# A change to a kernel

A Trainium2 kernel in raw Bass. Each change is traced through the code before it is run; then its result is given, and at the end why.

## The inputs

From the reference program:

~~~python
D_MODEL = 1024
BATCH = 1
SEQ = 512
DEPTH = 1
DEC_BATCH = 8
DEC_SEQ = 8
PAST_LEN = 4096
PAGE_SIZE = 128
N_META = 16
D_LRU = 1024
LRU_BLOCKS = 16
LRU_BW = D_LRU // LRU_BLOCKS
LRU_CONV = 4
LRU_C = 8.0
ML_HEADS = 4
D_ML = 1024
ML_DH = D_ML // ML_HEADS
MLSTM_CHUNK = 64
D_FF = 2816
FFN_CONV = 3
N_IN = D_LRU + 4 * D_ML + 2 * ML_HEADS + 2 * D_MODEL
EPS = 1e-6
kernel_name = "hawk_mlstm_parallel_gated_convffn_step"
~~~

The reference program's inputs, by name, type and shape:

~~~text
x_prompt: float32 [1, 512, 1024]
x_sample: float32 [8, 8, 1024]
state_lru_conv: float32 [1, 8, 3, 1024]
state_lru_h: float32 [1, 8, 1024]
state_mlstm_C: float32 [1, 8, 4, 256, 256]
state_mlstm_n: float32 [1, 8, 4, 256]
state_mlstm_m: float32 [1, 8, 4]
state_ffn_conv: float32 [1, 8, 2, 5632]
meta_tokens: float32 [16, 1024]
norm1_g: float32 [1, 1024]
w_in: float32 [1, 1024, 7176]
b_in: float32 [1, 7176]
lru_conv_w: float32 [1, 4, 1024]
lru_conv_b: float32 [1, 1024]
lru_w_r: float32 [1, 16, 64, 64]
lru_b_r: float32 [1, 1024]
lru_w_i: float32 [1, 16, 64, 64]
lru_b_i: float32 [1, 1024]
lru_lambda: float32 [1, 1024]
mlstm_head_g: float32 [1, 1024]
w_branch_a: float32 [1, 1024, 1024]
w_branch_b: float32 [1, 1024, 1024]
w_out: float32 [1, 1024, 1024]
norm2_g: float32 [1, 1024]
w_up: float32 [1, 1024, 5632]
ffn_conv_w: float32 [1, 3, 5632]
ffn_conv_b: float32 [1, 5632]
w_down: float32 [1, 2816, 1024]
final_g: float32 [1024]
~~~

## The kernel

This version passes the check below. Parts that the changes do not touch are left out, as marked.

~~~python
import numpy as np
import concourse.bass as bass
from concourse import mybir
from contextlib import ExitStack
F32 = mybir.dt.float32
F32R = mybir.dt.float32r
ALU = mybir.AluOpType
ACT = mybir.ActivationFunctionType
AX = mybir.AxisListType
ds = bass.ds
D = 1024
P = 128
KT = D // P
SEQ, META = 512, 16
TP = SEQ + META
NB, LS = 8, 8
T = TP + NB * LS
HALF = T // 2
M0 = META - 2
BEGIN = 512 - HALF
TD = T - META
TT = -(-T // P)
# ... lines 23 to 28 left out
UPT = 2 * FF // P
HK = FF // P // 2
# ... lines 31 to 43 left out
C_NS, C_FCB, C_FG = 256, 320, 364
# ... lines 45 to 56 left out
B_HALF = 2 * HK + 8
B_END = B_FFN + 2 * B_HALF
# ... lines 59 to 66 left out
SPLIT = 2 * P
GATE_W = 32 + HEADS
def job(n):
    f, part = n % 8, n // 8
    return (f, 0, SPLIT) if part == 0 else (f, SPLIT, T)
PARTS = (1, 2, 0, 3)
# ... lines 73 to 104 left out
TW = TT * P
# ... lines 106 to 116 left out
T_FIN = T_FFN + 2 * B_HALF
FC_SET = P // 18
FC = -(-UPT // FC_SET)
TB = 4 * T
SLOT = 4 * HK * P
# ... lines 122 to 127 left out
def ffn_tile(h, idx):
    return T_FFN + B_HALF * h + idx
def ffn_bank(n):
    h, idx = divmod(n, B_HALF)
# ... lines 132 to 140 left out
class Chain:
    def __init__(self, eng, sem):
        self.eng, self.sem, self.base, self.n = eng, sem, 0, 0
# ... lines 144 to 152 left out
    def loop(self, first, last, per, body):
        start = self.n
        with self.eng.Fori(first, last) as i:
# ... lines 156 to 158 left out
            assert self.n == per, (self.n, per)
# ... lines 160 to 169 left out
def hybrid_layer(nc, a, o):
    w_in, b_in = a["w_in"][0], a["b_in"][0]
    ctx = ExitStack()
    with ctx:
        base = 16512
        def sb(name, shape, off, dt=F32):
            return nc.alloc_sbuf_tensor_at(name, shape, dt, offset=base + off)
        def sem(name):
            return ctx.enter_context(nc.semaphore(name))
        o_a = 6 * SLOT
        o_c = o_a + 16 * TB
        o_b = o_c + 8 * TB
        o_h = o_b + 8 * TB
        o_p = o_h + 85568
# ... lines 184 to 188 left out
        xh = sb("xh", [P, 8, T], o_a, F32R)
        xl = sb("xl", [P, 8, T], o_a + 8 * TB, F32R)
# ... lines 191 to 198 left out
        x_tok = sb("x_tok", [P, TT, D], o_h)
        rrow = sb("rms_row", [P, T], o_h + 4 * D * TT)
        SB = 6 * TB + 10272 + 384
        assert 4 * D * TT + TB <= SB
        def head_slot(name, shape, off):
            return [sb(f"{name}{s}", shape, o_h + SB * s + off) for s in range(2)]
        q = head_slot("q", [P, 2, T], 0)
        k = head_slot("k", [P, 2, TW], 2 * TB)
        so = head_slot("sig_o", [P, 2, T], 2 * TB + 8 * TW)
        kt = head_slot("k_tok", [P, TT, DH], 4 * TB + 8 * TW)
        vt = head_slot("v_tok", [P, TT, VW], 4 * TB + 8 * TW + 5120)
        r = o_h + 2 * SB
        rows = sb("rows", [P, NROW, P], r)
        u = sb("u", [P, 8, UW], o_h + SB)
        hh = sb("hh", [P, 8, T], o_h + SB, F32R)
        bd = [sb("lru_w_r", [P, 8, P], o_h + SB + 32 * UW), sb("lru_w_i", [P, 8, P], o_p + 512 * NROW + 1024)]
# ... lines 215 to 218 left out
        th = [sb("lru_tanh0", [P, UN], o_b + 6 * TB), sb("lru_tanh1", [P, UN], r + 40 * UN)]
        us = [sb("uc_swapped0", [P, UN], o_h + 2 * TB + 8 * TW), sb("uc_swapped1", [P, UN], o_h)]
# ... lines 221 to 225 left out
        cs = sb("c_sample", [P, 4, 2, DH], r + 2 * TB)
        cp0 = sb("c_prompt0", [P, 2, VW], r + 2 * TB + 8192)
        e1 = r + 2 * TB + 10272
        wt1 = sb("w_t1", [P, TW], e1 + TB)
        nt = sb("num_tok", [P, TT, VW], e1 + TB + 4 * TW)
        assert 2 * TB + 10272 + TB + 4 * TW + 4 * TT * VW <= 25152
        qz = sb("q_padded", [P, 2, NB, 32], r + 25152)
        vf = sb("v_feat", [P, 2, TW], r + 27200)
        ebcs = [sb("e_int0", [P, T], r + 32320), sb("e_int1", [P, T], e1)]
        assert 32320 + TB + 2 * SB <= 85568
        late = sb("c_late", [P, 2, 2, DH], o_h + 8 * TB)
# ... lines 237 to 250 left out
        gbs = sb("sig_gb", [P, 8, T], o_h)
        mh = sb("mh", [P, 8, T], o_h + SB, F32R)
        ml = sb("ml", [P, 8, T], o_h + SB + 8 * TB, F32R)
        xsq = sb("x_sq", [P, 2, T], o_c)
        rbc = sb("rstd", [P, T], o_c + 2 * TB)
        fout = sb("f_out", [18 * FC_SET, FC, P], o_c + 3 * TB)
        gh = sb("gh", [P, HK, TD], o_h, F32R)
        gl = sb("gl", [P, HK, TD], o_h + HK * TB, F32R)
        r = o_h + 2 * HK * TB
# ... lines 260 to 263 left out
        pr = sb("product", [P, TD], o_c + 3 * TB + 8 * D)
        whi3 = sb("whi_third", [P, HK * P], o_p - 2 * SLOT, F32R)
        wlo3 = sb("wlo_third", [P, HK * P], o_p - SLOT, F32R)
        assert r + 72 * UPT <= o_p - 2 * SLOT
        gate_in_w = stage[:, 0, D + 296:D + 296 + 8 * KT].rearrange("p (k c) -> p k c", c=8)
        ghi, glo = whi3[:, 0:KT * GATE_W], wlo3[:, 0:KT * GATE_W]
        def gate_columns(ap):
            return bass.AP(ap.tensor, ap.offset, [ap.ap[0], [GATE_W, KT], [32, 2], [1, HEADS]])
        def ffn_weight(i):
            if i % 3 == 0:
# ... lines 274 to 280 stand in the diff
        r = o_p + 512 * NROW
        ident = sb("ident", [P, P], r)
        ones = sb("ones", [P, P], r + 512)
        wt = [sb("w_t0", [P, TW], r + 1024), wt1]
        gq = sb("gate_rows", [P, TW], r + 1024 + 4 * TW)
        r += 1024 + 8 * TW
        nst = sb("n_state", [P, NS, 8], r)
# ... lines 288 to 301 left out
        adram = nc.dram_tensor("decay_rows", [HEADS, TW], F32, kind="Internal").ap()
# ... lines 303 to 317 left out
        def of(z, t0=0, t1=T):
            return z[:, BEGIN + t0:BEGIN + t1]
        def of_first(z, t0=0, t1=T):
            return z[:, SPLIT + t0:SPLIT + t1]
        def ring_bank(n):
            return ring[:, n % 4 // 2, n % 2]
        def halves(m0):
            return (m0, HALF), (HALF, T)
# ... lines 326 to 329 left out
        def ffn_out(n):
            s = ffn_bank(n)
            return wide[(T_FFN + s) % 2] if s < 2 else bank2(s - 2)
# ... lines 333 to 335 left out
        CUT = 2 * P
        w_loaded = [sem("w_loaded0"), sem("w_loaded1")]
        w_hi, w_lo = sem("w_hi"), sem("w_lo")
        tile_done, tile_evicted = sem("tile_done"), sem("tile_evicted")
# ... lines 340 to 374 left out
        sq_sum = sem("sq_sum")
        xsq_done, ssum_done, x2_hi, x2_lo, frms, rbc_done = (
            sem("xsq_done"), sem("ssum_done"), sem("x2_hi"), sem("x2_lo"),
            sem("frms"), sem("rbc_done"))
        gate_conv, gelu_done, prod_done, g_hi, g_lo = (
            sem("gate_conv"), sem("gelu_done"), sem("prod_done"), sem("g_hi"), sem("g_lo"))
        fin_sq, fin_acc, fin_gain, fin_first, fin_last, fin_sum, fin_root, fin_rms, fin_turned = (
# ... lines 382 to 387 stand in the diff
        def aview(ap):
            return ap.rearrange("(r c) -> r c", c=P)
        block = ctx.enter_context(nc.Block())
        @block.sync
        def _(sp):
            def kview(w, kt_):
                return w.rearrange("(k p) m -> p k m", p=P)
# ... lines 395 to 407 left out
            def load_tile(dst, sems, i):
                if i == 0:
                    sp.dma_start(dst[0:META, 0], meta).then_inc(sems[0], 16)
                    sp.dma_start(dst[META:P, 0], xp[0:P - META]).then_inc(sems[0], 16)
                elif i < TT - 1:
                    sp.dma_start(dst[:, i], xp[P * i - META:P * i - META + P]).then_inc(sems[i], 16)
# ... lines 414 to 451 left out
            def head_col(n):
                h, part, j = n // 8, PARTS[n % 8 // 2], n % 2
                return D * (1 + part) + DH * h + P * j
# ... lines 455 to 492 left out
            def c_load(h, idx):
# ... lines 494 to 497 left out
                if h + 1 < HEADS and idx >= 6:
                    sp.wait_ge(tile_done, TILES["ltok", h + 1] + 1)
# ... lines 500 to 505 left out
            def spread_load(h):
# ... lines 507 to 509 left out
                sp.dma_start(wt[s][:, :], adram[h:h + 1, :].to_broadcast([P, TW])).then_inc(a_in[s], 16)
# ... lines 511 to 520 left out
            sp.wait_ge(tile_done, T_WA + 8)
# ... lines 522 to 576 left out
            for h in range(2):
                b0 = B_FFN + B_HALF * h
# ... lines 579 to 609 left out
            for i in range(TT):
                sp.wait_ge(y_act, i + 1)
                sp.wait_ge(y_dve, i + 1)
                if i == 0:
                    sp.dma_start(yp[0:P - META], y[META:P, 0]).then_inc(y_out, 16)
                elif i < TT - 1:
                    sp.dma_start(yp[P * i - META:P * i - META + P], y[:, i]).then_inc(y_out, 16)
# ... lines 617 to 623 left out
        def _(pool):
# ... lines 625 to 659 left out
            def xn_low(n):
                f, t0, t1 = job(n)
                pool.wait_ge(xn_hi, n + 1)
                pool.tensor_tensor(xl[:, f, t0:t1], xn_full[n % 4][:, 0:t1 - t0], xh[:, f, t0:t1].bitcast(F32),
# ... lines 664 to 685 left out
            for i in range(2 * B_HALF):
                b, n = B_FFN + i, D if i % B_HALF < 2 * HK else HK * P
                w_, l_ = ffn_weight(i)
                pool.wait_ge(w_hi, b + 1)
                pool.tensor_tensor(l_[:, 0:n], stage[:, b % 2, 0:n], w_[:, 0:n].bitcast(F32), ALU.subtract
                                   ).then_inc(w_lo, 1)
        @block.scalar
        def _(act):
            st = Chain(act, act_step)
            def hi(b, slot, n, t, loaded):
                act.wait_ge(w_loaded[slot], loaded)
                if t is not None:
                    act.wait_ge(tile_done, t)
                act.activation(whi[:, slot, 0:n], stage[:, slot, 0:n], ACT.Copy).then_inc(w_hi, 1)
# ... lines 700 to 703 left out
            def evict(t, out, in_, func, **kw_):
                act.wait_ge(tile_evicted, t)
                act.wait_ge(tile_done, t + 1)
# ... lines 707 to 726 left out
            def rms_of(i):
# ... lines 728 to 730 left out
                act.activation(rms[0:n, i:i + 1], ss[0:n, i:i + 1], ACT.Sqrt, scale=1.0 / D,
                               bias=eps[0:n]).then_inc(rms_done, 1)
            def raw_copy(n):
                f, t0, t1 = job(n)
                act.wait_ge(tile_done, T_XN + n + 1)
                act.activation(x_raw[:, f, t0:t1], ring_bank(n)[:, 0:t1 - t0], ACT.Copy).then_inc(raw_done, 1)
            def row_copy(part):
                t0, t1 = (0, SPLIT) if part == 0 else (SPLIT, T)
                act.wait_ge(rb_psum, part + 1)
                act.activation(rrow[:, t0:t1], bank[:, 3 - part, 0:t1 - t0], ACT.Copy).then_inc(rb_ready, 1)
            def xn_high(n):
                f, t0, t1 = job(n)
                act.wait_ge(tile_evicted, T_XN + n + 1)
                act.activation(xh[:, f, t0:t1], xn_full[n % 4][:, 0:t1 - t0], ACT.Copy).then_inc(xn_hi, 1)
            def columns(t, m0, m1):
                act.wait_ge(tile_done, t + 1)
# ... lines 747 to 755 left out
            act.wait_ge(tile_done, T_COLS + 1)
# ... lines 757 to 760 left out
            row_copy(0)
# ... lines 762 to 765 left out
                raw_copy(n + 4)
            act.wait_ge(gate_w_in, 16)
            act.wait_ge(const_done, 2)
            act.activation(gate_columns(ghi), gate_in_w.rearrange("p k (g h) -> p k g h", h=HEADS), ACT.Copy
                           ).then_inc(w_hi, 1)
            square_tile(4)
            rms_of(4)
            rms_of(3)
# ... lines 774 to 783 stand in the diff
            xn_high(7)
            raw_copy(10)
            raw_copy(11)
            for n in range(8, 12):
                xn_high(n)
                raw_copy(n + 4)
            for n in range(12, XN):
                xn_high(n)
            hi(2, 0, D, None, loads_of(2))
# ... lines 793 to 797 left out
            act.wait_ge(tile_done, t + 1)
# ... lines 799 to 802 left out
            act.activation(lam[0], lam[0], ACT.Exp, scale=-1.0).then_inc(lam_exp, 1)
            def hu(ap):
                return ap.rearrange("p (h t) -> p h t", h=2)
            def lru_sigmoids(p):
# ... lines 807 to 817 left out
                st(act.activation(th[p % 2][:, :], rg[:, :], ACT.Tanh, scale=negc[:, p:p + 1]))
            def lru_decay(p):
                act.activation(u[:, p, 0:UN], rg[:, :], ACT.Exp, scale=negc[:, p:p + 1]).then_inc(lru_exp, 1)
            def lru_root(p):
                act.wait_ge(lru_q, p + 1)
                act.activation(th[p % 2][:, :], th[p % 2][:, :], ACT.Sqrt, scale=-1.0).then_inc(lru_sq, 1)
# ... lines 824 to 829 left out
            def lru_period(g):
# ... lines 831 to 833 left out
                if g == LRU_EXP[7]:
                    act.wait_ge(gate_abs, 1)
                    act.activation(gs[:, 2, :], gs[:, 2, :], ACT.Exp, scale=-1.0).then_inc(gate_exp, 1)
# ... lines 837 to 845 left out
            def evict_u(g):
# ... lines 847 to 849 left out
                act.wait_ge(tile_done, t + 1)
                st(act.activation(u[:, g, U0:US], of(z, 0, TP), ACT.Identity, bias=bias))
                act.wait_ge(tile_evicted, t)
                act.activation(u[:, g, US:UW].rearrange("p (b l) -> p b l", l=UGR)[:, :, LW - 1:],
                               of(z, TP).rearrange("p (b l) -> p b l", l=LS), ACT.Identity, bias=bias
                               ).then_inc(tile_evicted, 1)
            def main_hi(g):
                b = B_U + g + 2
                hi(b, b % 2, D, main_tile(g) + 1, loads_of(b))
            def project_hi(n):
                b, t = B_HEAD + n, TILES["proj", n // 8, n % 8]
                hi(b + 1, (b + 1) % 2, D, t, loads_of(b + 1))
            def project(n):
                h, part, j = n // 8, PARTS[n % 8 // 2], n % 2
                t, s = TILES["proj", h, n % 8], h % 2
                z = wide[proj_slot(h, n % 8)]
                if h == HEADS:
# ... lines 867 to 869 left out
                    evict(t, gbs[:, jj, M0:], of(z, M0), ACT.Sigmoid, bias=cols[:, C_BGB + jj:C_BGB + jj + 1])
                    return
                dst = (q[s], k[s], vf, so[s])[part]
                bias = cols[:, C_BIN + 8 * (part + 1) + 2 * h + j:][:, 0:1]
                if part == 1 + 1 and h >= 2:
                    act.wait_ge(c_out[6 + j], 16 * (h - 1))
                if part in (1, 2):
                    act.wait_ge(tile_evicted, t)
                    act.wait_ge(tile_done, t + 1)
                    st(act.activation(dst[:, j, 0:T], of(z), ACT.Identity, bias=bias))
                    st.wait()
                    act.activation(late_pairs(dst[:, j, N0:TW]), grouped(of(z, N0), PAIR),
                                   ACT.Identity, bias=bias).then_inc(tile_evicted, 1)
                elif part == 0:
                    evict(t, dst[:, j, M0:], of(z, M0), ACT.Identity, scale=1.0 / 16, bias=qb[:, 2 * h + j:2 * h + j + 1])
                else:
                    evict(t, dst[:, j, M0:], of(z, M0), ACT.Sigmoid, bias=bias)
# ... lines 887 to 889 left out
            def v_tokens(h):
# ... lines 891 to 893 left out
                if h:
                    evict(TILES["vtok", h], dst, src, ACT.Copy)
                    act.wait_ge(tile_done, t + 1)
                else:
                    act.wait_ge(tile_done, t + 1)
# ... lines 899 to 910 left out
            for g in range(31):
# ... lines 912 to 917 left out
                elif g < 16:
# ... lines 919 to 921 left out
                    evict(t, merged[:, f, M0:], of(wide[t % 2], M0), ACT.Sigmoid, bias=cols[:, C_BGA + f:C_BGA + f + 1])
# ... lines 923 to 933 left out
            act.activation(guard, bank[:, 3, 0:4 * TT], ACT.Exp, scale=-1.0).then_inc(guard_ready, 1)
# ... lines 935 to 966 left out
            act.wait_ge(tile_done, T_WB)
# ... lines 968 to 970 left out
            hi(B_WB + 1, (B_WB + 1) % 2, D, T_WB, loads_of(B_WB + 1))
            def wb_pair(i):
                for j in range(2):
                    f = 2 * i + j
                    if not isinstance(i, int) or f:
                        hi(B_WB + f + 1, (B_WB + j + 1) % 2, D, T_WB + f, 16 * i + loads_of(B_WB + j + 1))
# ... lines 977 to 985 left out
            def ffn_hi(i):
                b, n = B_FFN + i, D if i % B_HALF < 2 * HK else HK * P
                act.wait_ge(w_loaded[b % 2], loads_of(b))
                if i:
                    act.wait_ge(tile_done, T_FFN + i - 2)
                act.activation(ffn_weight(i)[0][:, 0:n], stage[:, b % 2, 0:n], ACT.Copy).then_inc(w_hi, 1)
            def out_pair(i, final=False):
                for j in range(2):
# ... lines 994 to 997 left out
                    else:
                        hi(b + 1, (B_OUT + j + 1) % 2, D, t, 16 * i + loads_of(B_OUT + j + 1))
# ... lines 1000 to 1002 left out
                    act.activation(flat(xh[:, ds(f, 1), M0:]), flat(resid[:, ds(f, 1), M0:]), ACT.Copy,
                                   scale=cols[:, ds(f + C_N2, 1)]).then_inc(x2_hi, 1)
# ... lines 1005 to 1008 left out
            def rms_root():
                act.wait_ge(ssum_done, 1)
                act.activation(rbc[:, M0:], of(bank2(0), M0), ACT.Sqrt, scale=1.0 / D, bias=eps).then_inc(frms, 1)
            rms_root()
            ffn_hi(2)
            for h in range(2):
                i0 = B_HALF * h
# ... lines 1016 to 1018 left out
                def product_hi(k_):
                    act.wait_ge(prod_done, HK * h + k_ + 1)
                    act.activation(gh[:, k_], pr[:, :], ACT.Copy).then_inc(g_hi, 1)
# ... lines 1022 to 1032 left out
                if h == 0:
                    for i in range(2 * HK + 3, B_HALF + 2):
                        ffn_hi(i)
                else:
                    def square(m):
                        act.wait_ge(tile_evicted, ffn_tile(1, 2 * HK + m) + 1)
                        if m >= 3:
                            act.wait_ge(fin_acc, m - 2)
                        act.activation((facc if m == 0 else fsq[1 + m % 2])[:, META:T], resid[:, m, META:], ACT.Square
                                       ).then_inc(fin_sq, 1)
                        act.wait_ge(fin_sq, m + 1)
                        act.activation(resid[:, m, META:], resid[:, m, META:], ACT.Copy,
                                       scale=cols[:, C_FG + m:C_FG + m + 1]).then_inc(fin_gain, 1)
# ... lines 1046 to 1054 left out
                    st.wait()
                    act.activation(fout[0:rest, full], bank2(0)[0:rest, P * full:P * full + P], ACT.Copy
                                   ).then_inc(fc_evicted, 1)
                    square(2)
                    ffn_hi(i0 + 2 * HK + 6)
                    square(3)
                    ffn_hi(i0 + 2 * HK + 7)
                    for m in range(4, 7):
# ... lines 1063 to 1084 stand in the diff
            stt, ts, tt, cpy = dve.scalar_tensor_tensor, dve.tensor_scalar, dve.tensor_tensor, dve.tensor_copy
            def mul_add(out, in0, scalar, in1, op0=ALU.mult, op1=ALU.add):
                return stt(out=out, in0=in0, scalar=scalar, in1=in1, op0=op0, op1=op1)
            def square_tile(i, count):
                n = P if i < TT - 1 else LAST
                dve.wait_ge(x_in[i], 16 if i < TT - 1 else 32)
                dve.wait_ge(const_done, 2)
                if count:
# ... lines 1093 to 1100 left out
            def xn_scaled(n):
                f, t0, t1 = job(n)
                dve.wait_ge(rb_ready, n // 8 + 1)
                dve.wait_ge(raw_done, n + 1)
                if 4 <= n < 12:
                    dve.wait_ge(xn_lo, n - 3)
                elif n >= 12:
                    dve.wait_ge(xn_lo_b, n - 11)
                mul_add(xn_full[n % 4][:, 0:t1 - t0], ring_bank(n)[:, 0:t1 - t0], cols[:, C_N1 + f:C_N1 + f + 1],
                        rrow[:, t0:t1], ALU.mult, ALU.mult).then_inc(tile_evicted, 1)
            def xn_low(n):
                f, t0, t1 = job(n)
                dve.wait_ge(xn_hi, n + 1)
                tt(xl[:, f, t0:t1], xn_full[n % 4][:, 0:t1 - t0], xh[:, f, t0:t1].bitcast(F32), ALU.subtract
                   ).then_inc(xn_lo_b, 1)
            st.link(dve.memset(bd[0][:, :, :], 0.0))
            dve.memset(bd[1][:, :, :], 0.0).then_inc(bd_zero, 1)
            dve.wait_ge(const_done, 2)
            rms_diag(0, 1)
            square_tile(1, 0)
            rms_diag(1, 2)
            dve.wait_ge(tile_evicted, T_XN)
            for n in range(4):
# ... lines 1124 to 1138 stand in the diff
            xn_scaled(11)
            for n in range(10, 14):
                xn_low(n)
                xn_scaled(n + 2)
            for n in (14, 15):
                xn_low(n)
            st(dve.memset(u[:, :, 0:LW - 1], 0.0))
            def log1p_first(y, z, z2, p):
                st.link(ts(z, y, 2.0, None, ALU.add))
# ... lines 1148 to 1151 left out
            def log1p_terms(z2, p, m0, m1):
                for m in range(m0, m1, -1):
                    st.link(mul_add(p, p, 1.0 / (2 * m + 1), z2, ALU.add, ALU.mult))
            def log1p_rest(y, z, z2, p, m0=LSE_TERMS - 1):
                log1p_terms(z2, p, m0, 0)
                st.link(mul_add(p, p, 1.0, z, ALU.add, ALU.mult))
# ... lines 1158 to 1165 left out
            def lru_rates():
# ... lines 1167 to 1172 left out
                st.link(tt(lam[4], lam[4], lam[1], ALU.add))
                ts(negc, lam[4], -LRU_C, None, ALU.mult).then_inc(negc_ready, 1)
                st(cpy(nst[:, 1:NS, :], cols[:, C_NS:C_NS + 64].rearrange("p (b n) -> p b n", n=8)))
            def conv(f):
# ... lines 1177 to 1182 left out
                st.link(ts(uc[:, f], u[:, f, 0:UN], w[0], cols[:, C_CB + f:C_CB + f + 1], ALU.mult, ALU.add))
# ... lines 1184 to 1191 left out
            def lru_square(p):
# ... lines 1193 to 1199 left out
                mul_add(t_[:, :], rg[:, :], 1.0, t_[:, :], ALU.add, ALU.mult).then_inc(lru_q, 1)
            def lru_scan(p):
# ... lines 1202 to 1207 left out
                dve.tensor_tensor_scan(out=x, data0=a_, data1=i_[:, :], initial=0.0, op0=ALU.mult, op1=ALU.add
# ... lines 1209 to 1222 left out
            def gates_abs():
                dve.wait_ge(tile_evicted, T_GATE + 1)
                st.link(ts(f_, f_, gbias[:, 1:2], None, ALU.add))
# ... lines 1226 to 1233 left out
            def gates_max():
                st.link(cpy(yy, f_))
                st.link(cpy(s3, ig))
                st.link(tt(first(s4), first(f_), mst, ALU.add))
                st.link(tt(first(s3), first(s4), first(ig), ALU.max))
                st.link(dve.memset(first(yy), NEG))
                st.link(dve.tensor_tensor_scan(out=s4, data0=yy, data1=s3, initial=0.0, op0=ALU.add, op1=ALU.max))
            def gates_sum():
# ... lines 1242 to 1244 left out
                st.link(dve.tensor_tensor_scan(out=s3, data0=yy, data1=f_, initial=0.0, op0=ALU.mult, op1=ALU.add))
            def gates_rows():
                A, M, Bc = yy, s4, s3
                st(dve.memset(gq[0:96 + HEADS, TP + PAIR:TW], 0.0))
# ... lines 1249 to 1251 left out
                st(cpy(late_pairs(gq[0:HEADS, N0:TW]), grouped(A[:, N0:T], PAIR)))
                st(tt(gq[32:32 + HEADS, 0:N0], ig[:, 0:N0], Bc[:, 0:N0], ALU.subtract))
                st(tt(late_pairs(gq[32:32 + HEADS, N0:TW]), grouped(ig[:, N0:T], PAIR), grouped(Bc[:, N0:T], PAIR),
                      ALU.subtract))
                st(cpy(gq[96:96 + HEADS, 0:N0], M[:, 0:N0]))
                st(cpy(late_pairs(gq[96:96 + HEADS, N0:TW]), grouped(M[:, N0:T], PAIR)))
            def gates_inter():
                A, M = yy, s4
                st(cpy(gq[64:64 + HEADS, 0:P], A[:, 0:P]))
                for c in range(1, TT):
                    e = P * c + (P if c < 4 else TAIL)
                    st(ts(gq[64:64 + HEADS, P * c:e], A[:, P * c:e], M[:, P * c - 1:P * c], None, ALU.add))
                st(tt(gq[64:64 + HEADS, sam].rearrange("p (b l) -> p b l", l=LS),
                      A[:, sam].rearrange("p (b l) -> p b l", l=LS),
                      mst.rearrange("p (b o) -> p b o", o=1).to_broadcast([HEADS, NB, LS]), ALU.add))
# ... lines 1267 to 1272 left out
            def evict_wa(f):
                t = T_WA + f
                dve.wait_ge(tile_done, t + 1)
                dve.wait_ge(tile_evicted, t)
                tt(merged[:, f, M0:], of(wide[t % 2], M0), merged[:, f, M0:], ALU.mult).then_inc(tile_evicted, 1)
# ... lines 1278 to 1317 left out
            def mask_add(h):
# ... lines 1319 to 1321 left out
                st(tt(w4, w4, mask[:, 0:1, :].to_broadcast([P, 4, P]), ALU.add))
                w5 = wt[s][:, P * 4:TW]
                tt(w5, w5, mask[:, 1, :], ALU.add).then_inc(masked, 1)
# ... lines 1325 to 1334 left out
            for h in range(HEADS):
# ... lines 1336 to 1360 left out
                for c in range(TT):
# ... lines 1362 to 1398 left out
                    for p in range(2):
                        at = PAIR + LS * p + LS - 1
                        st.link(dve.tensor_reduce(wsum[:, p:p + 1], w[:, at:P:2 * PAIR], axis=AX.X, op=ALU.add))
# ... lines 1402 to 1407 left out
                    st(tt(nall.rearrange("p (j b) i -> p j b i", b=2), ntmp.rearrange("p (j b) i -> p j b i", b=2),
                          NU(n).rearrange("p (i j b) -> p j b i", i=2, j=4)[:, :, 2:4, :], ALU.add))
# ... lines 1410 to 1420 left out
                    mul_add(rtok, nss, 1.0 / DH, ng, ALU.mult, ALU.add).then_inc(var_done, 1)
# ... lines 1422 to 1432 left out
                    for j in range(2):
# ... lines 1434 to 1440 left out
                        mul_add(grouped(hb[:, f, N0:T], PAIR), late_pairs(bank2(j)[:, N0:TW]), gcol,
# ... lines 1442 to 1448 left out
            def wb_pair(i):
                for j in range(2):
                    f, t = 2 * i + j, T_WB + 2 * i + j
                    g_, m_ = gbs[:, ds(f, 1), M0:], merged[:, ds(f, 1), M0:]
                    dve.wait_ge(tile_done, t + 1)
                    dve.wait_ge(tile_evicted, t)
                    tt(flat(g_), of(wide[(T_WB + j) % 2], M0), flat(g_), ALU.mult).then_inc(tile_evicted, 1)
                    dve.wait_ge(tile_evicted, t + 1)
                    tt(flat(m_), flat(m_), flat(g_), ALU.add).then_inc(m_done, 1)
# ... lines 1458 to 1467 left out
            def out_pair(i):
                for j in range(2):
                    f, t = 2 * i + j, T_OUT + 2 * i + j
                    r_ = resid[:, ds(f, 1), M0:]
                    dve.wait_ge(tile_done, t + 1)
                    tt(flat(r_), of(wide[(T_OUT + j) % 2], M0), flat(r_), ALU.add).then_inc(tile_evicted, 1)
# ... lines 1474 to 1478 left out
                    st(tt(rbc[:, M0:], rbc[:, M0:], xsq[:, j, M0:], ALU.add))
# ... lines 1480 to 1486 left out
            def accumulate(m):
                dve.wait_ge(fin_sq, m + 1)
                if m > 1:
                    dve.wait_ge(fin_acc, m - 1)
                tt(facc[:, META:T], facc[:, META:T], fsq[1 + m % 2][:, META:T], ALU.add).then_inc(fin_acc, 1)
            hist = cols[:, C_FC:C_FC + P * NB].rearrange("p (b c) -> p b c", c=P)
            for h in range(2):
                def evict_up(k_, j):
                    idx = 2 * k_ + j
                    t, ft = ffn_tile(h, idx), k_ + HK * h + UPT // 2 * j
                    z, U = ffn_out(B_HALF * h + idx), up[:, j]
                    dve.wait_ge(tile_done, t + 1)
                    st(tt(grouped(U[:, US0:UW_F - UG], UG)[:, :, FW - 1:], grouped(of(z, TP), LS),
                          grouped(rbc[:, TP:T], LS), ALU.mult))
                    tt(U[:, 0:US0], of(z, M0, TP), rbc[:, M0:TP], ALU.mult).then_inc(tile_evicted, 1)
# ... lines 1502 to 1506 left out
                def conv(k_, j):
# ... lines 1508 to 1511 left out
                    st.link(ts(c_, U[:, 0:CV_N], w[0], bias, ALU.mult, ALU.add))
# ... lines 1513 to 1526 left out
                def product_lo(k_):
                    dve.wait_ge(g_hi, HK * h + k_ + 1)
                    tt(gl[:, k_], pr[:, :], gh[:, k_].bitcast(F32), ALU.subtract).then_inc(g_lo, 1)
                if h:
                    dve.wait_ge(tile_done, T_FFN + B_HALF)
# ... lines 1532 to 1544 left out
                for m in range(8):
                    t, r_, z = ffn_tile(h, 2 * HK + m), resid[:, m, META:], ffn_out(B_HALF * h + 2 * HK + m)
                    if h and m == 7:
                        break
                    dve.wait_ge(tile_done, t + 1)
                    tt(r_, of(z, META), r_, ALU.add).then_inc(tile_evicted, 1)
                    if h and m == 0:
                        for b_ in (facc, fsq[2], f7):
                            st(dve.memset(b_[:, 0:META], 0.0))
                            st(dve.memset(b_[:, T:TW], 0.0))
                        st.wait()
# ... lines 1556 to 1582 stand in the diff
                if not isinstance(t, int) or t >= 2:
                    pe.wait_ge(tile_evicted, t - 1)
            def split_product(z, slot, kn, xh_, xl_, wait_k=None, ks=None, weight=None, m0=0):
                wh, wl = weight or (whi[:, slot], wlo[:, slot])
                for kk in ks or range(kn):
                    if wait_k:
                        wait_k(kk)
                    for m, (w, x) in enumerate(((wh, xh_), (wh, xl_), (wl, xh_))):
                        for t0, t1 in halves(m0):
                            last = pe.matmul(of(z, t0, t1), w[:, kk * P:kk * P + P], x[:, kk, t0:t1],
                                             start=kk == 0 and m == 0, stop=kk == kn - 1 and m == 2)
                return last
            def gemm(b, t, bslot, tslot, kn, xh_, xl_, wait_k=None, m0=M0, free=None):
# ... lines 1596 to 1600 left out
                split_product(wide[tslot], bslot, kn, xh_, xl_, wait_k, m0=m0).then_inc(tile_done, 1)
            pe.wait_ge(const_done, 2)
            pe.wait_ge(n1_in, 16)
            pe.transpose(ring_bank(3)[:, 0:8], rows[0:8, 0, :], ident[0:8, 0:8]).then_inc(tile_done, 1)
            def row_transposes(t, m0, m1):
# ... lines 1606 to 1608 left out
                last.then_inc(tile_done, 1)
            def turn(n, tiles):
                f, t0, t1 = job(n)
                for i in tiles:
                    m = P if i < TT - 1 else LAST
                    pe.wait_ge(x_in[i], 32 if i in (0, TT - 1) else 16)
                    last = pe.transpose(ring_bank(n)[:, P * i - t0:P * i - t0 + m], x_tok[0:m, i, P * f:P * f + P],
                                        ident[0:m, 0:m])
                return last
            def part_step(z, M, wh, wl, kk, part):
                f, t0, t1 = job(8 * part + kk)
                pe.wait_ge(xn_lo_b if part else xn_lo, kk + 1)
                for m, (w, x) in enumerate(((wh, xh), (wh, xl), (wl, xh))):
                    last = pe.matmul(of_first(z, t0, t1)[0:M], w[:, M * kk:M * kk + M], x[:, f, t0:t1],
                                     start=kk == 0 and m == 0, stop=kk == KT - 1 and m == 2)
                return last
            def gate_step(part, kk):
                pe.wait_ge(w_lo, 1)
                return part_step(bank2(0), GATE_W, ghi, glo, kk, part)
            def first_step(part, kk):
                pe.wait_ge(w_lo, 2)
                pe.wait_ge(rb_ready, 2)
                return part_step(bank2(1), P, whi[:, 1], wlo[:, 1], kk, part)
# ... lines 1632 to 1635 left out
            for n in range(4):
                turn(n, [1]).then_inc(tile_done, 1)
            def rms_rows(part):
                tiles = range(2) if part == 0 else range(2, TT)
                for i in tiles:
                    m = P if i < TT - 1 else LAST
                    pe.wait_ge(diag_done, i + 1)
                    last = pe.matmul(bank[:, 3 - part, P * (i - tiles[0]):P * (i - tiles[0]) + m], ones[0:m, :],
                                     diag[i][0:m, 0:m], start=i == tiles[0], stop=True, skip_group_check=True)
                last.then_inc(rb_psum, 1)
            rms_rows(0)
            def next_turn(n, tiles):
                pe.wait_ge(tile_evicted, T_XN + n - 3)
                turn(n, tiles).then_inc(tile_done, 1)
            def late_turn(n):
# ... lines 1651 to 1661 stand in the diff
            gate_step(0, 3)
            gate_step(0, 4)
            late_turn(12)
            gate_step(0, 5)
            late_turn(13)
            gate_step(0, 6)
            gate_step(0, 7)
            gate_step(1, 0)
# ... lines 1670 to 1672 left out
            gate_step(1, 1)
            late_turn(15)
            for kk in range(2, 8, 2):
                first_step(0, kk)
                first_step(0, kk + 1)
                if kk < 6:
                    gate_step(1, 1 + kk // 2)
# ... lines 1680 to 1684 left out
            for kk in (4, 5, 6):
                gate_step(1, kk)
            gate_step(1, 7).then_inc(tile_done, 1)
            for kk in range(7):
                first_step(1, kk)
            first_step(1, 7).then_inc(tile_done, 1)
            def lru_gates(p):
# ... lines 1692 to 1706 left out
                for hf in range(2):
                    c_ = slice(UH * hf, UH * hf + UH)
                    for g, k_, m_ in ((0, A, A), (0, B, B), (1, A, B), (1, B, A)):
                        x_ = us[p % 2][k_, c_] if g else uc[k_, p, c_]
                        last = pe.matmul(bank[m_, 2 * g + hf, 0:UH], bd[g][k_, p, m_], x_, start=True, stop=True,
# ... lines 1712 to 1718 left out
            def fill(h, n, ks=range(KT)):
                b, t = (B_HEAD if h else B_HEAD0) + 8 * h + n, TILES["proj", h, n]
                if ks[0] == 0:
# ... lines 1722 to 1727 left out
                last = split_product(wide[proj_slot(h, n)], b % 2, KT, xh, xl, ks=ks, m0=m0)
                if ks[-1] == KT - 1:
                    last.then_inc(tile_done, 1)
# ... lines 1731 to 1739 left out
            def k_tokens(h):
# ... lines 1741 to 1745 left out
                tokens(turned("ktok", h), k[h % 2], range(4)).then_inc(tile_done, 1)
            def v_tokens(h):
                if h:
                    begin(TILES["vtok", h])
                    tokens(turned("vtok", h), vf, range(4)).then_inc(tile_done, 1)
# ... lines 1751 to 1756 left out
                tokens(turned("ltok", h), vf, [4], DH).then_inc(tile_done, 1)
# ... lines 1758 to 1765 left out
            for f in range(8):
                t = T_WA + f
                gemm(B_WA + f, t, (B_WA + f) % 2, t % 2, KT, hh, hl, None if f else lambda kk: pe.wait_ge(lru_lo_, kk + 1))
# ... lines 1769 to 1784 left out
            for h in range(HEADS):
# ... lines 1786 to 1800 left out
                def values(c):
# ... lines 1802 to 1806 left out
                    def across(t0, M, done):
                        pe.wait_ge(qe_done, 6 * h + 6)
                        pe.wait_ge(z_evicted, kap)
                        for ii in range(2):
                            last = pe.matmul(Y(n)[0:M], qe[:, ii, t0:t0 + M], cp[s][:, ii, :], start=False,
# ... lines 1812 to 1830 left out
                    w = wt[s][:, P * c:TW]
# ... lines 1832 to 1895 left out
            for f in range(2):
                gemm(B_WB + f, T_WB + f, (B_WB + f) % 2, (T_WB + f) % 2, KT, xh, xl,
                     None if f else lambda kk: pe.wait_ge(hb_lo, kk + 1))
# ... lines 1899 to 1906 left out
            for f in range(8):
                gemm(B_OUT + f, T_OUT + f, (B_OUT + f) % 2, (T_OUT + f) % 2, KT, mh, ml,
                     None if f else lambda kk: pe.wait_ge(m_lo, kk + 1))
            def x2_arrived(kk):
                pe.wait_ge(x2_lo, kk + 1)
                if kk == 6:
                    pe.wait_ge(sq_sum, 1)
                    for t0, t1 in halves(M0):
                        last = pe.matmul(of(bank2(0), t0, t1), ones[:, :], rbc[:, t0:t1],
                                         start=True, stop=True)
                    last.then_inc(ssum_done, 1)
            def ffn_begin(n):
                pe.wait_ge(w_lo, B_FFN + n + 1)
                before = ffn_before(n)
                if before is not None:
                    pe.wait_ge(tile_evicted, before + 1)
                elif ffn_bank(n) < 2:
                    pe.wait_ge(tile_evicted, T_FFN + n - 1)
                else:
                    pe.wait_ge(frms, 1)
            def ffn_steps(n, kn, xh_, xl_, ks, wait_k=None, m0=M0, at=0):
                w, l, z = *ffn_weight(n), ffn_out(n)
                for kk in ks:
                    if wait_k:
                        wait_k(kk)
                    for m, (w_, x_) in enumerate(((w, xh_), (w, xl_), (l, xh_))):
                        for t0, t1 in halves(m0):
                            last = pe.matmul(of(z, t0, t1), w_[:, kk * P:kk * P + P], x_[:, kk, t0 - at:t1 - at],
                                             start=kk == 0 and m == 0, stop=kk == kn - 1 and m == 2)
                return last
            for h in range(2):
                n0 = B_HALF * h
                for idx in range(2 * HK):
                    ffn_begin(n0 + idx)
                    ffn_steps(n0 + idx, KT, xh, xl, range(KT), x2_arrived if n0 + idx == 0 else None
                              ).then_inc(tile_done, 1)
                d0 = n0 + 2 * HK
                def arrived(kk):
                    pe.wait_ge(g_lo, HK * h + kk + 1)
                def down_steps(m, ks, wait_k=None):
                    return ffn_steps(d0 + m, HK, gh, gl, ks, wait_k, META, META)
                for m in range(2):
                    ffn_begin(d0 + m)
# ... lines 1950 to 1956 stand in the diff
                        pe.wait_ge(tile_evicted, T_FFN + d0 + 1)
                        for n in range(FC):
                            ft, w_ = FC_SET * n, 18 * min(FC_SET, UPT - FC_SET * n)
                            last = pe.transpose(bank2(0)[0:w_, P * n:P * n + P],
                                                flast[:, ft:ft + w_ // 18].rearrange("p f r -> p (f r)"), ident[:, :])
                        last.then_inc(fc_done, 1)
            def sums(buf, tiles, start=True, stop=True):
                for i in tiles:
                    z = fsum[0][:, i:i + 1] if i < 2 else fsum[1][:, i - 2:i - 1]
                    last = pe.matmul(z, buf[:, P * i:P * i + P], ones[:, 0:1], start=start and i in (0, 2), stop=stop,
                                     skip_group_check=True)
                return last
            def turns(i, fs):
                n = P if i < TT - 1 else LAST
                for f in fs:
# ... lines 1972 to 1998 stand in the diff
        "w_out", "norm2_g", "w_up", "ffn_conv_w", "ffn_conv_b", "w_down", "final_g"]
_OUTS = [("y_prompt", (1, SEQ, D)), ("y_sample", (NB, LS, D)),
         ("p_lru_conv", (1, 1, 3, D)), ("p_lru_h", (1, 1, D)), ("p_mlstm_C", (1, 1, HEADS, DH, DH)),
         ("p_mlstm_n", (1, 1, HEADS, DH)), ("p_mlstm_m", (1, 1, HEADS)), ("p_ffn_conv", (1, 1, 2, 2 * FF)),
         ("s_lru_conv", (1, NB, 3, D)), ("s_lru_h", (1, NB, D)), ("s_mlstm_C", (1, NB, HEADS, DH, DH)),
         ("s_mlstm_n", (1, NB, HEADS, DH)), ("s_mlstm_m", (1, NB, HEADS)), ("s_ffn_conv", (1, NB, 2, 2 * FF))]
def kernel(**inputs):
# ... lines 2006 to 2018 left out
~~~

## The check

Each version is built for the chip and then run in the instruction-level simulator with its race detector on. The run must end, and the outputs must be finite and agree with the reference within bounds. A version can fail by a data race, a semaphore race, a deadlock, NaN or inf, wrong values, a read of memory that it has not written, or a refusal by the build. The simulator fills memory that was never written with NaN and refuses most reads of bytes that still belong to an earlier tile. The race detector takes semaphore waits and drains, with what follows from them, as order. Queue order serves between TensorE's matmuls and transposes, except in the row-tile case below; on another engine it does not order a compute instruction's write after an earlier compute instruction's read, whatever the distance. It also counts as data races, when nothing orders them, two engines on one PSUM bank and 32-partition quadrant, reads included; two matmuls from different row tiles of one tiling mode into one bank and quadrant; and two Pool instructions in which different Q7 cores both read or both write the same 16 partitions, the cores being counted from each operand's start partition. A wait on an engine's compute instruction covers its earlier compute instructions. Most reads of SBUF or PSUM bytes last written under another tensor's name are refused, padding included.

## Change 1, to the kernel above

~~~diff
--- before.py
+++ after.py
@@ -274,7 +274,8 @@
                 return whi3[:, :], wlo3[:, :]
             s = (B_FFN + i % 3 - 1) % 2
             return whi[:, s], wlo[:, s]
-        y = sb("y", [P, TT, D], o_h)
+        y = sb("y", [P, TT, D], o_a + 16 * TW)
+        assert 16 * TW + 4 * TT * D <= 16 * TB
         fsq = [sb("fin_sum", [P, TW], o_a), sb("fin_sq0", [P, TW], o_a + 4 * TW), sb("fin_sq1", [P, TW], o_a + 8 * TW)]
         facc, f7 = fsq[0], sb("fin_last", [P, TW], o_a + 12 * TW)
         cols = sb("cols", [P, NROW * P], o_p)
@@ -382,6 +383,7 @@
             sem("fin_sq"), sem("fin_acc"), sem("fin_gain"), sem("fin_first"), sem("fin_last"), sem("fin_sum"),
             sem("fin_root"), sem("fin_rms"), sem("fin_turned"))
         y_act, y_dve = sem("y_act"), sem("y_dve")
+        fin_half = sem("fin_half")
         y_out = sem("y_out")
         lru_out, n_out, m_out, f_out = sem("lru_out"), sem("n_out"), sem("m_out"), sem("f_out")
         act_step, dve_step, pool_step = sem("act_step"), sem("dve_step"), sem("pool_step")
@@ -774,10 +776,10 @@
             for n in (2, 3):
                 xn_high(n)
                 raw_copy(n + 4)
+            hi(1, 1, D, None, 16)
+            row_copy(1)
             xn_high(4)
             xn_high(5)
-            hi(1, 1, D, None, 16)
-            row_copy(1)
             raw_copy(8)
             raw_copy(9)
             xn_high(6)
@@ -1063,22 +1065,28 @@
                         square(m)
             act.activation(misc[:, 205:206], eps, ACT.Sqrt)
             act.wait_ge(fin_acc, 5)
-            for n, (t0, t1) in enumerate(((META, CUT), (CUT, T))):
+            def last_square(n):
+                t0, t1 = halves(META)[n]
                 act.wait_ge(fin_first, n + 1)
                 act.activation(fsq[2][:, t0:t1], resid[:, 7, t0:t1], ACT.Square).then_inc(fin_sq, 1)
             def root(n):
                 i0, i1 = (0, 2) if n == 0 else (2, TT)
                 act.wait_ge(fin_sum, n + 1)
                 act.activation(rmsf[:, i0:i1], fsum[n], ACT.Sqrt, scale=1.0 / D, bias=eps).then_inc(fin_root, 1)
-            root(0)
-            for i in range(TT):
+            def scale(i):
                 n = P if i < TT - 1 else LAST
-                if i == 1:
-                    root(1)
                 act.wait_ge(fin_rms, 1 if i < 2 else 2)
                 act.wait_ge(fin_turned, i + 1)
                 act.activation(y[0:n, i, 0:512], final[i][0:n, 0:512], ACT.Copy, scale=rmsf[0:n, i:i + 1]
                                ).then_inc(y_act, 1)
+            last_square(0)
+            root(0)
+            scale(0)
+            scale(1)
+            last_square(1)
+            root(1)
+            for i in range(2, TT):
+                scale(i)
         @block.vector
         def _(dve):
             st = Chain(dve, dve_step)
@@ -1124,15 +1132,15 @@
                 xn_scaled(n)
             square_tile(3, 1)
             rms_diag(2, 3)
-            xn_scaled(4)
-            xn_scaled(5)
             rms_diag(3, 5)
             rms_diag(4, 5)
-            for n in range(6, 10):
+            for n in range(4, 8):
                 xn_scaled(n)
             dve.wait_ge(w_hi, 2)
             dve.wait_ge(w_lo, 1)
             tt(wlo[:, 1, 0:D], stage[:, 1, 0:D], whi[:, 1, 0:D].bitcast(F32), ALU.subtract).then_inc(w_lo, 1)
+            xn_scaled(8)
+            xn_scaled(9)
             xn_low(8)
             xn_scaled(10)
             xn_low(9)
@@ -1556,27 +1564,35 @@
                     if h and m >= 2:
                         accumulate(m - 1)
             accumulate(6)
-            dve.wait_ge(tile_done, t + 1)
-            for t0, t1 in ((META, CUT), (CUT, T)):
+            def last_add(n):
+                t0, t1 = halves(META)[n]
+                if n:
+                    dve.wait_ge(tile_done, t + 1)
+                else:
+                    dve.wait_ge(fin_half, 1)
                 tt(resid[:, 7, t0:t1], of(z, t0, t1), resid[:, 7, t0:t1], ALU.add).then_inc(fin_first, 1)
-            for n, (t0, t1) in enumerate(((META, CUT), (CUT, T))):
                 dve.wait_ge(fin_first, n + 1)
                 ts(f7[:, t0:t1], resid[:, 7, t0:t1], cols[:, C_FG + 7:C_FG + 8], None, ALU.mult).then_inc(fin_last, 1)
-            dve.wait_ge(fin_sq, 9)
-            dve.wait_ge(fin_acc, 6)
-            tt(facc[:, CUT:T], facc[:, CUT:T], fsq[2][:, CUT:T], ALU.add).then_inc(fin_acc, 1)
             def inverse(n):
                 i0, i1 = (0, 2) if n == 0 else (2, TT)
                 dve.wait_ge(fin_root, n + 1)
                 dve.reciprocal(rmsf[:, i0:i1], rmsf[:, i0:i1]).then_inc(fin_rms, 1)
-            inverse(0)
-            for i in range(TT):
+            def scale(i):
                 n = P if i < TT - 1 else LAST
-                if i == 2:
-                    inverse(1)
                 dve.wait_ge(fin_rms, 1 if i < 2 else 2)
                 dve.wait_ge(fin_turned, i + 1)
                 ts(y[0:n, i, 512:], final[i][0:n, 512:], rmsf[0:n, i:i + 1], None, ALU.mult).then_inc(y_dve, 1)
+            last_add(0)
+            dve.wait_ge(fin_sq, 8)
+            dve.wait_ge(fin_acc, 6)
+            tt(facc[:, META:CUT], facc[:, META:CUT], fsq[2][:, META:CUT], ALU.add).then_inc(fin_acc, 1)
+            inverse(0)
+            scale(0)
+            scale(1)
+            last_add(1)
+            inverse(1)
+            for i in range(2, TT):
+                scale(i)
         @block.tensor
         def _(pe):
             def begin(t):
@@ -1651,11 +1667,11 @@
                 next_turn(n, range(2, TT))
             for n in range(4, 8):
                 next_turn(n, range(2))
+            gate_step(0, 0)
+            rms_rows(1)
             late_turn(8)
             late_turn(9)
-            gate_step(0, 0)
             gate_step(0, 1)
-            rms_rows(1)
             late_turn(10)
             late_turn(11)
             gate_step(0, 2)
@@ -1950,7 +1966,7 @@
                     down_steps(m, range(HK - 1), None if m else arrived)
                 for m in range(2):
                     down_steps(m, [HK - 1], None if m else arrived).then_inc(tile_done, 1)
-                for m in range(2, 8):
+                for m in range(2, 7 if h else 8):
                     ffn_begin(d0 + m)
                     down_steps(m, range(HK)).then_inc(tile_done, 1)
                     if h and m == 2:
@@ -1972,27 +1988,41 @@
                     x_ = f7[:, P * i:P * i + n] if f == 7 else resid[:, f, P * i:P * i + n]
                     last = pe.transpose(final[i][0:n, P * f:P * f + P], x_, ident[:, :])
                 return last
-            pe.wait_ge(fin_acc, 6)
-            pe.wait_ge(tile_evicted, ffn_tile(1, 2 * HK + 6) + 1)
-            sums(facc, range(2), stop=False)
+            def half_steps(part, ks):
+                n = 2 * B_HALF - 1
+                w, l, z = *ffn_weight(n), ffn_out(n)
+                t0, t1 = halves(META)[part]
+                for kk in ks:
+                    for m, (w_, x_) in enumerate(((w, gh), (w, gl), (l, gh))):
+                        last = pe.matmul(of(z, t0, t1), w_[:, kk * P:kk * P + P], x_[:, kk, t0 - META:t1 - META],
+                                         start=kk == 0 and m == 0, stop=kk == HK - 1 and m == 2)
+                return last
+            ffn_begin(2 * B_HALF - 1)
+            half_steps(0, range(HK)).then_inc(fin_half, 1)
+            half_steps(1, range(3))
             pe.wait_ge(fin_gain, 7)
             pe.wait_ge(fc_evicted, 1)
             turns(0, range(7))
-            pe.wait_ge(fin_sq, 8)
-            sums(fsq[2], range(2), start=False).then_inc(fin_sum, 1)
+            turns(1, range(7))
+            pe.wait_ge(tile_evicted, ffn_tile(1, 2 * HK + 6) + 1)
+            pe.wait_ge(fin_acc, 7)
+            sums(facc, range(2)).then_inc(fin_sum, 1)
             pe.wait_ge(fin_last, 1)
             turns(0, [7]).then_inc(fin_turned, 1)
-            turns(1, range(8)).then_inc(fin_turned, 1)
-            pe.wait_ge(fin_acc, 7)
-            sums(facc, range(2, TT)).then_inc(fin_sum, 1)
+            turns(1, [7]).then_inc(fin_turned, 1)
+            half_steps(1, range(3, HK)).then_inc(tile_done, 1)
+            sums(facc, range(2, TT), stop=False)
+            pe.wait_ge(y_act, 1)
+            pe.wait_ge(y_dve, 1)
+            turns(4, range(7))
+            pe.wait_ge(fin_sq, 9)
+            sums(fsq[2], range(2, TT), start=False).then_inc(fin_sum, 1)
             pe.wait_ge(fin_first, 2)
             pe.wait_ge(fin_last, 2)
             turns(2, range(8)).then_inc(fin_turned, 1)
             pe.wait_ge(fin_root, 2)
             turns(3, range(8)).then_inc(fin_turned, 1)
-            pe.wait_ge(y_act, 1)
-            pe.wait_ge(y_dve, 1)
-            turns(4, range(8)).then_inc(fin_turned, 1)
+            turns(4, [7]).then_inc(fin_turned, 1)
 _INS = ["x_prompt", "x_sample", "state_lru_conv", "state_lru_h", "state_mlstm_C", "state_mlstm_n",
         "state_mlstm_m", "state_ffn_conv", "meta_tokens", "norm1_g", "w_in", "b_in", "lru_conv_w", "lru_conv_b",
         "lru_w_r", "lru_b_r", "lru_w_i", "lru_b_i", "lru_lambda", "mlstm_head_g", "w_branch_a", "w_branch_b",
~~~

### Trace

1. Hunks in order.
 - `y` moves to `o_a + 16 * TW`.
 - Semaphore `fin_half` is added.
 - ACT: `hi(1,...)` and `row_copy(1)` go before `xn_high(4)`.
 - ACT tail: squares of row 7 split at `halves(META)`, second square after `scale(1)`.
 - DVE front: `rms_diag(3)` and `(4)` before `xn_scaled(4)`; `wlo[:,1]` before `xn_scaled(8)`.
 - DVE tail: `last_add(0)` on `fin_half`, `facc[META:CUT]` gets the last square, `last_add(1)` late.
 - PE front: `gate_step(0, 0)` and `rms_rows(1)` before `late_turn(8)`.
 - PE tail: m = 7 leaves the loop and becomes `half_steps`, with turns and sums interleaved.

2. Sizes. T = 592, HALF = 296, BEGIN = 216, TW = 640, TB = 2368, CUT = 256. `y` occupies o_a+10240 to o_a+30720; the limit 16·TB is 37888, so the assert holds. `f7` ends at 12·2560/… : its offset is 4·TW·3 = 7680, its length 2560, so it ends at 10240, exactly where `y` starts. No overlap with `fsq`.

3. Who else holds those bytes? `xh` (o_a to +18944) and `xl`. Their last readers are the up-projection matmuls of h = 1. Both writers of `y` wait `fin_turned`, posted by a later PE instruction, and a wait covers that engine's earlier ones. The writers of `xl` are behind `x2_lo`, which PE waited. `y` is read only by DMA after `y_act` and `y_dve`. Closed. The move also keeps `y` off `gh` and `gl`, which `half_steps(1, ...)` still reads. Hidden tensors in `o_a` are not printed.

4. Front, can the new order deadlock? PE finishes `next_turn(7)` on `tile_evicted` T_XN+4, given by `xn_scaled(0..3)`. `gate_step(0,0)` needs `w_lo` 1 and `xn_lo` 1, which rest on the gate copy and `xn_high(0)`, both early on ACT. `rms_rows(1)` needs `diag_done` 5. DVE gives it after `rms_diag(3,5)` and `(4,5)`, needing ACT `rms_of(4)`, `rms_of(3)`; ACT does those before `xn_high(2)`, and `rms_of(3)` needs DVE `square_tile(3,1)`, which is earlier. ACT then blocks in `row_copy(1)` on `rb_psum` 2, reachable without `xn_high(4)`.

5. DVE `xn_scaled(4..7)`: the last needs `raw_done` 8 and `xn_lo` 4, from `raw_copy(7)` and `xn_high(3)`, both before `hi(1)` on ACT. Then `w_hi` 2 comes from `hi(1)`. `xn_scaled(8)` needs `rb_ready` 2, `xn_lo` 5 (after `xn_high(4)`, which needs `xn_scaled(4)`), and `raw_done` 9. That copy needs `late_turn(8)`, which needs eviction T_XN+5, given by `xn_scaled(4)`. `xn_scaled(9)` is the same one step on. `xn_low(8)` needs `xn_hi` 9: ACT passes `raw_copy(10)` and `(11)`, turned after `xn_scaled(6)` and `(7)`. No cycle. Eviction and turn order stays n = 0, 1, 2 and on, so counts keep their meaning.

6. PSUM at the front: `rms_rows(1)` writes `bank[:, 2]`; `row_copy(0)` reads `bank[:, 3]`; `gate_step` is in `bank2(0)`. `first_step` in `bank2(1)` waits `rb_ready` 2. Distinct banks or ordered.

7. Tail: split of the last product. `of(z, 16, 296)` is columns 232:512, the first bank of z; `of(z, 296, 592)` is 512:808, the second. DVE `last_add(0)` reads only the first while PE writes only the second. The Trainium skill's PSUM page makes a collision a matter of one bank and quadrant, so none here. The old CUT = 256 split would have stopped inside the first bank; the new one meets the edge. `fin_half` sits on the last matmul of half 0.

8. Where do `final` and `fsum` lie, the definitions being left out? The earlier order bounds it: `sums(facc, range(2))` and `turns(0, range(7))` ran with no wait on DVE's reads of z, so `fsum[0]` and `final[0]` are outside z's banks, and `final[1]` likely is too. `turns(2)` did not wait `fin_root`, so neither `fsum` is in `final[2]`; `turns(3)` did, so both fit `final[3]`, the pair of tile m = 6. That likely leaves z in `final[2]`, matching `fin_first` 2 before `turns(2)`. `final[4]` waits only for y 1, so it reuses `final[0]`. Thus the turns and sums now between the two parts of half 1 likely touch other banks, and z's start bit then survives them.

9. Does `fsum[1]` share a bank with `fsum[0]`, which ACT `root(0)` reads while PE sums tiles 2..4? Those two were unordered before as well, so a shared bank would already race; they lie apart. The start at i = 2 clears bits for the bank, i = 3 and 4 overwrite, and `sums(fsq[2], ..., start=False)` adds. `turns(4, range(7))` between them is in `final[0]`.

10. `turns(1, range(7))` precedes the `tile_evicted` wait for m = 6. Is its data and bank free? `fin_gain` 7 comes after ACT's `square(6)`, which waited that same eviction, so it is implied.

11. Counts. `fin_acc`: `accumulate(1..6)` is 6, the new add 7. `fin_sq`: 7 squares, `last_square(0)` 8, `last_square(1)` 9. DVE waits 8 and reads `fsq[2][16:256]`, inside the 16:296 written. `fsq[2]` was last read by `accumulate(5)`, covered by `fin_acc` 5. `facc` 0:16 and 592:640 are zeroed, so sums over 128-wide tiles read written bytes. Tile 2 reads `fsq[2]` 256:384, filled from both squares, after `fin_sq` 9.
 Tile 0 and 1's sum now has rows 0..6 plus row 7 in `facc`: complete, not doubled. Tiles 2..4 have row 7 only through `fsq[2]`: complete.

12. Cycle at the tail? PE posts `fin_half`; DVE `last_add(0)`; ACT `last_square(0)`; DVE `fin_acc` 7; PE `fin_sum` 1, `fin_turned` 1 and 2; then `tile_done` for m = 7. ACT and DVE scale tiles 0 and 1, then DVE `last_add(1)` on `tile_done` and ACT `last_square(1)` on `fin_first` 2. PE waits y 1, then `fin_sq` 9, both reached. `fin_root` 2 frees `final[3]`; `turns(4, [7])` gives `fin_turned` 5. `f7[:, 128:256]` for tile 1 is inside 16:296. Every wait is fed.

13. `tile_done` for m = 7 is incremented once, since the loop ends at 7 for h = 1. `ffn_begin(2 * B_HALF - 1)` keeps the weight and m = 5 eviction waits. `t` and `z` in `last_add` are those at the `break`, m = 7.

14. Weighing: no fault found. The riskiest new access is DVE's read of z's first half beside PE's writes of the second, closed by `halves(META)` landing on column 512 and `fin_half`. Residual risk is in the unprinted `final`/`fsum` placement and other tenants of `o_a`. The forecast is a pass.

Verdict before the run: it passes the check (chance of passing: 88 in 100).

### Result

The version passed the check. It also gave the right result on a Trainium2 chip.

## Why change 1 passed

A near version failed with a data race:

~~~text
RaceCondition: Single-core race (core 0)
WRITE(y_130) without proper synchronization with prior op READ(gh_122) which is PE instruction #7599, but this WRITE is only synchronized with PE instructions through #7596.
Prior Instruction I-12594 :  PE Matmult out=[dt.float32@ring_set+512:[[2048, 128], [1, 296]]] in=[dt.float32r@gh_122_set+2008:[[6336, 128], [1, 296]], dt.float32r@wlo_51_set+384:[[2816, 128], [1, 128]]] start_tensor_calc=False stop_tensor_calc=False tile_size=(128, 128) tile_position=(0, 0) 
[cut]
~~~

From that version to this one:

~~~diff
--- before.py
+++ after.py
@@ -275,5 +275,6 @@
             s = (B_FFN + i % 3 - 1) % 2
             return whi[:, s], wlo[:, s]
-        y = sb("y", [P, TT, D], o_h)
+        y = sb("y", [P, TT, D], o_a + 16 * TW)
+        assert 16 * TW + 4 * TT * D <= 16 * TB
         fsq = [sb("fin_sum", [P, TW], o_a), sb("fin_sq0", [P, TW], o_a + 4 * TW), sb("fin_sq1", [P, TW], o_a + 8 * TW)]
         facc, f7 = fsq[0], sb("fin_last", [P, TW], o_a + 12 * TW)
@@ -776,8 +777,8 @@
                 xn_high(n)
                 raw_copy(n + 4)
+            hi(1, 1, D, None, 16)
+            row_copy(1)
             xn_high(4)
             xn_high(5)
-            hi(1, 1, D, None, 16)
-            row_copy(1)
             raw_copy(8)
             raw_copy(9)
@@ -1132,13 +1133,13 @@
             square_tile(3, 1)
             rms_diag(2, 3)
-            xn_scaled(4)
-            xn_scaled(5)
             rms_diag(3, 5)
             rms_diag(4, 5)
-            for n in range(6, 10):
+            for n in range(4, 8):
                 xn_scaled(n)
             dve.wait_ge(w_hi, 2)
             dve.wait_ge(w_lo, 1)
             tt(wlo[:, 1, 0:D], stage[:, 1, 0:D], whi[:, 1, 0:D].bitcast(F32), ALU.subtract).then_inc(w_lo, 1)
+            xn_scaled(8)
+            xn_scaled(9)
             xn_low(8)
             xn_scaled(10)
@@ -1667,9 +1668,9 @@
             for n in range(4, 8):
                 next_turn(n, range(2))
+            gate_step(0, 0)
+            rms_rows(1)
             late_turn(8)
             late_turn(9)
-            gate_step(0, 0)
             gate_step(0, 1)
-            rms_rows(1)
             late_turn(10)
             late_turn(11)
~~~

The delicate place is the tail of the last down-projection. PE posts `turns(1, [7]).then_inc(fin_turned, 1)` and only then issues `half_steps(1, range(3, HK))`, which still reads `gh` and `gl`. ACT and DVE scale tiles 0 and 1 into `y` on `fin_turned` 1 and 2, so nothing orders those writes after the reads.

The near version had `y = sb("y", [P, TT, D], o_h)`, the start of `gh`. `gh` has 6336 floats per partition, 25344 bytes, and `y` takes 20480. The named matmul reads `gh` from element 2008 = 3·576 + 280 and `wlo` from 384 = 3·128. It is the kk = 3 low-weight step of half 1. Its bytes begin at 8032. Tile 1's DVE half covers 6144 to 8192, so the writer is likely DVE's `scale(1)`, and #7596 likely the turn it waited for.

This version puts `y` at `o_a + 16 * TW`, bytes 10240 to 30720 of `xh`/`xl`. Their up-projection readers precede `fin_turned` on PE, and `f7` ends at 10240. The space comes from the code. That the wait covers only PE work up to its instruction is shown by the message.

The trace in hindsight. Step 3 decided it: moving `y` "keeps `y` off `gh` and `gl`, which `half_steps(1, ...)` still reads", with the old readers of `xh` and `xl` covered by `fin_turned`. That is the near version's fault exactly, and step 2's 10240, 30720 and 37888 recount correctly. Step 8, with steps 9 and 7 leaning on it, inferred the places of `final` and `fsum` from the earlier waits, because their definitions are left out; the clean run settles that no bank conflict or lost sum arises there. It also settles the doubt about other tenants of `o_a`, and the front reordering in steps 4 to 6, whose producers are partly left out. The chip run gave the right result too.

To carry over. When matmul steps are moved behind the turns whose semaphore releases an output's writers, check by byte range whether that output buffer overlaps operands those later matmuls still read.
